# A change to a kernel

A Trainium2 kernel in raw Bass. Each change is traced through the code before it is run; then its result is given, and at the end why.

## The inputs

From the reference program:

~~~python
D_MODEL = 2048
BATCH = 1
SEQ = 512
DEPTH = 1
Q_BLOCK = 128
HEAD_WIDTH = 128
MLA_HEADS = (D_MODEL // 2) // HEAD_WIDTH
MLA_NOPE_DIM = 128
MLA_ROPE_DIM = 64
MLA_V_DIM = 128
MLA_QK_DIM = MLA_NOPE_DIM + MLA_ROPE_DIM
MLA_Q_RANK = 768
MLA_KV_RANK = 512
MLA_WIDTH = MLA_HEADS * MLA_V_DIM
FOX_HEADS = (D_MODEL // 2) // HEAD_WIDTH
FOX_HEAD_DIM = HEAD_WIDTH
FOX_WIDTH = FOX_HEADS * FOX_HEAD_DIM
D_MIX = MLA_WIDTH + FOX_WIDTH
ROPE_THETA = 10000.0
NORM_EPS = 1e-6
IN_SPLITS = (MLA_Q_RANK, MLA_KV_RANK, MLA_ROPE_DIM, MLA_WIDTH,
             FOX_WIDTH, FOX_WIDTH, FOX_WIDTH, FOX_HEADS, FOX_WIDTH)
D_IN = (MLA_Q_RANK + MLA_KV_RANK + MLA_ROPE_DIM + MLA_WIDTH
        + 4 * FOX_WIDTH + FOX_HEADS)
D_MIX_2 = D_MODEL
RMS_EPS = 1e-6
NEG_INF = -1e30
TINY = 1e-30
WIDTH_A = D_MIX_2 // 2
HEAD_DIM_A = 128
N_HEADS_A = WIDTH_A // HEAD_DIM_A
N_KV_A = 2
GROUP_A = N_HEADS_A // N_KV_A
KV_A = N_KV_A * HEAD_DIM_A
CMP_BLOCK = 32
CMP_STRIDE = 16
CMP_HIDDEN = 256
def setup_inputs(seed=0):
    out = dict(first_inputs(seed))
    for name, value in second_inputs(seed + 1).items():
        if name != "x":
            out[name + "_2"] = value
    return out
def setup_inputs(seed=0):
    import zlib
    import numpy as np
    out = dict(_drawn_inputs(seed))
    spreads = {}
    factors = {'g_q_latent': 8.0,
     'g_kv_latent': 7.053,
     'g_post': 4.019,
     'cmp_k_w1_2': 3.95,
     'cmp_k_w2_2': 3.97,
     'cmp_k_pos_2': 8.0,
     'cmp_v_pos_2': 6.965,
     'sinks_2': 27.795,
     'norm_g_2': 8.0,
     'final_g_2': 32.801}
    for name, (base, spread) in spreads.items():
        noise = np.random.default_rng([zlib.crc32(name.encode()), seed]).standard_normal(out[name].shape)
        drawn = base * np.exp(spread * noise) if base else spread * noise
        out[name] = __import__('jax').numpy.asarray(drawn.astype(out[name].dtype))
    for name, factor in factors.items():
        out[name] = (out[name] * factor).astype(out[name].dtype)
    return out
~~~

## The kernel

This version passes the check below. Parts that the changes do not touch are left out, as marked.

~~~python
import math
from contextlib import ExitStack
import concourse.bass as bass
from concourse import mybir
import numpy as np
F32 = mybir.dt.float32
F32R = mybir.dt.float32r
BF16 = mybir.dt.bfloat16
I32 = mybir.dt.int32
ALU = mybir.AluOpType
ACT = mybir.ActivationFunctionType
AX = mybir.AxisListType
S = 512
P = 128
NQ = S // P
D = 2048
KT = D // P
QR_T, KV_T = 6, 4
NHEAD = 8
NPAIR = 8
# ... lines 21 to 24 left out
SLOTS = 4
# ... lines 26 to 31 left out
U_MLA = U_G6 + 4
U_OUT1 = U_MLA + 32
U_CMPIN = U_OUT1 + 12 + 8 * 5
# ... lines 35 to 49 left out
N_MLA = N_G6 + 2
N_OUT1 = N_MLA + 28
# ... lines 52 to 58 left out
PAIRS = (5, 4)
FEWER = (4 * 5, 4 * 9)
# ... lines 61 to 68 left out
WCOL = [0, 256, 512, 768]
BANDED = 896
EARLY = [10, 11, 8, 9, 0, 1, 2, 3, 4, 5, 6, 12, 13, 14, 15, 7]
# ... lines 72 to 78 stand in the diff
MLA_TILES = [6, 4, 4, 3, 3, 6, 4, 4]
FIRST_BANK = {2: 0, 3: 1, 4: 2}
PRE = [32, 32, 32, 0]
SC_FOX, SC_MLA, SC_A, SC_B = 128 ** -0.5, 192 ** -0.5, 128 ** -0.5, 64 ** -0.5
class At:
    def __init__(self, base, lap=0, per=0):
        self.base, self.lap, self.per = base, lap, per
    def __call__(self, more=0):
        return self.base + more + self.lap * self.per if self.per else self.base + more
    def on(self, more):
        return At(self.base + more, self.lap, self.per)
    def slot(self):
        assert self.per % SLOTS == 0
        return self.base % SLOTS
    def round(self):
        fewer = 0 if self.base < U_CMPIN else FEWER[0] if self.base < U_LAST else FEWER[1]
        r = (self.base - fewer) // SLOTS
        return r + self.lap * (self.per // SLOTS) if self.per else r
def lap(h):
    return 16 + 6 * h + (8 if h > 3 else 0)
def conv(w, q, i=0):
    return PAIRS_AT[w] + 8 * q + i
def pair_slot(w, q, i):
    return (conv(w, q, i) + (1 if i == 6 and w == 0 and q == PAIRS[0] - 1 else 0)) % SLOTS
def taken(w, j):
    return OUT_N[w] + j + 1 + (2 if w == 1 and j >= 6 else 0)
# ... lines 105 to 110 left out
def _build(nc, d, ctx):
# ... lines 112 to 114 left out
    def place(name, shape, dtype=F32, offset=None):
        size = int(np.prod(shape[1:])) * (2 if dtype == BF16 else 4)
        if offset is None:
            offset = at["next"]
            at["next"] = offset + -(-size // 32) * 32
        at[name] = offset
        assert offset + size <= base + arena, (name, offset + size - base - arena)
        return nc.alloc_sbuf_tensor_at(name, shape, dtype, offset=offset)
    raw = [place(f"raw{s}", [P, 1024]) for s in range(SLOTS)]
    wh = [place(f"wh{s}", [P, 1024], F32R) for s in range(SLOTS)]
    wl = [place(f"wl{s}", [P, 1024], F32R) for s in range(SLOTS)]
    xh = place("xh", [P, KT, S], F32R)
    xl = place("xl", [P, KT, S], F32R)
    o = place("o", [P, KT, S])
    rb = place("rb", [P, S])
    y = place("y", [P, S])
    yv = place("yv", [P, S])
    e_t = place("e_t", [P, S])
    gate = place("gate", [P, S])
# ... lines 134 to 137 left out
    ones = place("ones", [P, P])
# ... lines 139 to 147 left out
    stage = at["next"]
    acc = place("acc", [P, S], offset=at["prob"])
# ... lines 150 to 152 left out
    def pair(name, shape, offset=None):
# ... lines 154 to 191 left out
    wsum = place("wsum", [P, 1024], offset=stage)
    p1 = place("p1", [P, 256], offset=at["gate"])
    p16 = place("p16", [P, 256], offset=at["gate"] + 1024)
    p15 = place("p15", [P, 256], offset=at["rb"] + 30720)
# ... lines 196 to 202 stand in the diff
    vcp = place("vcp", [96, 2, P], F32R)
    gat = place("gat", [P, NQ, 24])
    kv0 = at["next"]
    def group_kv(g, where):
        def both(name, shape, first, second):
            return place(name + "_h", shape, F32R, first), place(name + "_l", shape, F32R, second)
        end = where + 4352
        last = at["ptl"] + 5120 if g else end + 10240
# ... lines 211 to 239 left out
    def c(name, j=0, w=1):
        return cvec[:, cv[name][0] + j:cv[name][0] + j + w]
    def bank(name):
        return ctx.enter_context(nc.psum_tensor(name, [P, S], F32))
    sb = [bank(f"scores{i}") for i in range(4)]
    pj = [bank(f"strip{i}") for i in range(2)]
    po, px = bank("outputs"), bank("odds")
# ... lines 247 to 254 left out
    def sem(name):
        return ctx.enter_context(nc.semaphore(name))
    raw_full = [sem(f"raw_full{s}") for s in range(SLOTS)]
    w_hi, w_lo, w_used = sem("w_hi"), sem("w_lo"), sem("w_used")
    cvec_in, consts_in, x_in = sem("cvec_in"), sem("consts_in"), [sem(f"x_in{i}") for i in range(9)]
    pos_in, tri_in, tab2_in = sem("pos_in"), sem("tri_in"), sem("tab2_in")
    x_hi, x_lo, sq_done, sq_used = sem("x_hi"), sem("x_lo"), sem("sq_done"), sem("sq_used")
    acc_ready, sum_done, ms_done, rs_done, rb_done = (sem("acc_ready"), sem("sum_done"), sem("ms_done"),
                                                      sem("rs_done"), sem("rb_done"))
    y_done, ev_act, r_done = sem("y_done"), sem("ev_act"), sem("r_done")
# ... lines 265 to 272 left out
    red, tab, lfs, lft, cumd = sem("red"), sem("tab"), sem("lfs"), sem("lft"), sem("cumd")
    lat_act, cumh, cum_out = sem("lat_act"), sem("cumh"), sem("cum_out")
    bias_in, bias_masked = sem("bias_in"), sem("bias_masked")
    xn_in, xn_done, xn_out = sem("xn_in"), sem("xn_done"), sem("xn_out")
    xn_in2 = sem("xn_in2")
    xr1_in, xr1c_in, x_added = sem("xr1_in"), sem("xr1c_in"), [sem(f"x_added{i}") for i in range(4)]
    gad, hact, hdve, hpe, fin, stored = sem("gad"), sem("hact"), sem("hdve"), sem("hpe"), sem("fin"), sem("stored")
    blk_made, blk_hi, blk_lo, hid_turned = sem("blk_made"), sem("blk_hi"), sem("blk_lo"), sem("hid_turned")
    prescaled, fin_pool = sem("prescaled"), sem("fin_pool")
    kraw_in, kr_roped, kr_hi = sem("kraw_in"), sem("kr_roped"), sem("kr_hi")
    scaled, part_done = sem("scaled"), sem("part_done")
    low_out, low_in = sem("low_out"), sem("low_in")
# ... lines 285 to 290 stand in the diff
    diag_done, spread = sem("diag_done"), sem("spread")
    vg_hi, vg_lo = sem("vg_hi"), sem("vg_lo")
    four_done, raw_first, first_hi, first_lo = sem("four_done"), sem("raw_first"), sem("first_hi"), sem("first_lo")
    block = ctx.enter_context(nc.Block())
    @block.sync
    def _(sp):
        sp.dma_start(cvec[:, :n], d["cvec"]).then_inc(cvec_in, 16)
        def x_part(i):
            tiles = slice(X_PARTS[i], X_PARTS[i + 1])
            sp.dma_start(o[:, tiles, :], d["xt"][:, tiles, :]).then_inc(x_in[i], 16)
        def first_unit(u):
            sp.dma_start(raw[u % SLOTS][:, :], d["w"][u, :, :]).then_inc(raw_full[u % SLOTS], 16)
# ... lines 303 to 351 left out
        for hf in range(2):
# ... lines 353 to 360 left out
    def _(g):
# ... lines 362 to 364 left out
        g.wait_ge(x_lo, KT)
        g.dma_start(trif[:, :], d["tri"]).then_inc(tri_in, 16)
        for h in range(NHEAD):
# ... lines 368 to 373 left out
                    w = P * (t + 1)
                    g.dma_start(d["decay"][:, ROW[t]:ROW[t] + w], cum[:, 0:w]).then_inc(cum_out, 16)
                g.wait_ge(cum_out, 16 * NQ)
# ... lines 377 to 386 stand in the diff
        def x_is_added(j):
            g.wait_ge(x_added[j % 4], 16 * (j // 4 + (j % 4 >= ADDED)))
        def xn_store(k0):
            g.dma_start(d["xn"][:, k0:k0 + 4, :], o[:, k0:k0 + 4, :]).then_inc(xn_out, 16)
        for j in range(ADDED, KT):
            if j >= ADDED + 4:
                x_is_added(j - 4)
            g.wait_ge(scaled, j + 1 - ADDED)
            g.dma_start(o[:, j, :], d["xt"][:, j, :], accum_op=ALU.add).then_inc(x_added[j % 4], 16)
            if j == 7:
                g.wait_ge(xn_done, ADDED)
# ... lines 398 to 410 left out
        def residual(j):
            g.dma_start(o[:, j, :], d["xn"][:, j, :]).then_inc(res_in[j // 2 - 2], 16)
# ... lines 413 to 419 left out
        for q_ in range(PAIRS[1]):
# ... lines 421 to 434 left out
        for hf in range(2):
# ... lines 436 to 438 left out
    def three(pe, out, ah, al, bh, bl, first, last, shared=False):
        pe.matmul(out, ah, bh, start=first, stop=False, skip_group_check=shared)
        pe.matmul(out, ah, bl, start=False, stop=False, skip_group_check=shared)
        return pe.matmul(out, al, bh, start=False, stop=last, skip_group_check=shared)
    def unit(pe, u, tiles, out, first, last, operand=(xh, xl), ready=None, free=None, used=True):
# ... lines 444 to 458 left out
    def pe_scores(pe, a, qq, kk, stacked=None):
        plain = stacked is None
        for t in range(NQ):
            keys = slice(0, P * (t + 1))
            mine = slice(P * t, P * t + P)
# ... lines 464 to 476 left out
    def pe_out(pe, a, vv, first=True, last=True, outs_done=None):
# ... lines 478 to 492 left out
    def pe_together(pe, u, n_at, steps, count, order=NATURAL, strips=(0, 1)):
        for j in steps:
            pe.wait_ge(x_lo, count + j + 1)
            for s in strips:
                at_ = At(u + 2 * (j // 8) + s)
                if j % 8 == 0:
                    pe.wait_ge(w_lo, at_(1))
                if j == 0 and n_at + s >= 2:
                    pe.wait_ge(y_done, n_at + s - 1)
                cols = slice(P * (j % 8), P * (j % 8) + P)
                ins = three(pe, pj[(n_at + s) % 2][:, :], wh[at_.slot()][:, cols], wl[at_.slot()][:, cols],
# ... lines 504 to 516 stand in the diff
                        pe.matmul(outs[s][:, :], wh[slot][:, at_ + P * s:at_ + P * s + P], xh[:, j, :],
                                  start=j == 0, stop=False)
                    pe.wait_ge(w_lo, u0 + u + 1)
                    for s in range(4):
                        pe.matmul(outs[s][:, :], wl[slot][:, at_ + P * s:at_ + P * s + P], xh[:, j, :],
                                  start=False, stop=False)
                    pe.wait_ge(x_lo, count + j + 1)
                    for s in range(4):
                        ins = pe.matmul(outs[s][:, :], wh[slot][:, at_ + P * s:at_ + P * s + P], xl[:, j, :],
                                        start=False, stop=False)
                steps = []
            if u == 7:
                steps = [(2 * u + a, s) for s in range(4) for a in range(2)]
            if halved and u == 0:
                pe.wait_ge(first_hi, 1)
                pe.wait_ge(x_hi, 1)
                for s in range(4):
                    pe.matmul(outs[s][:, :], wh[0][:, P * s:P * s + P], xh[:, 0, :], start=True, stop=False)
# ... lines 535 to 537 left out
                pe.wait_ge(x_lo, 1)
                for s in range(4):
                    pe.matmul(outs[s][:, :], wh[0][:, P * s:P * s + P], xl[:, 0, :], start=False, stop=False)
                steps = steps[4:]
            for j, s in steps:
                if s == 0:
                    pe.wait_ge(x_lo, count + j + 1)
                    pe.wait_ge(w_lo, u0 + u + 1)
                cols = slice(512 * (j % 2) + P * s, 512 * (j % 2) + P * s + P)
                ins = three(pe, outs[s][:, :], wh[slot][:, cols], wl[slot][:, cols], xh[:, j, :], xl[:, j, :],
                            j == 0, j == KT - 1)
                if j == KT - 1 and s < 3:
                    ins.then_inc(four_done, 1)
                if j == KT - 1 and s == summed[1]:
                    pe.wait_ge(consts_in, 16 * 5)
                    pe_sum(pe, summed[0])
            ins.then_inc(w_used, 1)
    def pe_values(pe, u0, first):
        for u in range(8):
            slot = (u0 + u) % SLOTS
# ... lines 558 to 560 left out
            if first and u == 0:
                mine = [slice(P * t, P * t + P) for t in range(NQ)]
# ... lines 563 to 573 left out
            for i, (j, t) in enumerate(steps):
# ... lines 575 to 581 left out
                if first and j == KT - 1 and t == 0:
                    pe.wait_ge(consts_in, 16 * 5)
                    pe.wait_ge(sq_used, KT)
                    for t_ in range(NQ):
                        end = pe.matmul(px[:, t_:t_ + 1], acc[:, P * t_:P * t_ + P], ones[:, 0:1], start=t_ == 0,
                                        stop=t_ == NQ - 1, skip_group_check=True)
                    end.then_inc(sum_done, 1)
            ins.then_inc(w_used, 1)
    def pe_sum(pe, i, squares=acc):
        if i == 0:
            pe.wait_ge(sq_used, KT)
# ... lines 593 to 608 stand in the diff
                mine = slice(P * t, P * t + P)
                pe.wait_ge(diag_done, NQ * k_ + t + 1)
                ins = pe.matmul(out[:, mine], ones[:, :], gate[:, mine], start=t == 0, stop=t == NQ - 1,
                                skip_group_check=True)
            ins.then_inc(spread, 1)
    @block.tensor
    def _(pe):
# ... lines 616 to 619 left out
        half(pe, At(8), 0, 0, None, into=po)
        pe_spread(pe, 0, (px,))
        half(pe, At(9), 0, 1, None, into=po)
# ... lines 623 to 638 left out
        def fox_out(h):
            pe.wait_ge(o_done, h)
            for t in range(NQ):
                pe.wait_ge(pt_lo, 4 * h + t + 1)
                cols = slice(COL[t], COL[t] + S - P * t)
                mine = slice(P * (h % 4), P * (h % 4) + P)
# ... lines 645 to 742 left out
        pe.wait_ge(y_done, n0(5))
        with pe.Fori(0, 3) as p:
            mla(p, At(U_MLA + 8, p, 8), At(N_MLA + 7, p, 7), True)
        mla(3, At(U_OUT1), At(N_OUT1), False)
        for steps, strips in ((range(13, 15), (0,)), (range(13, 15), (1,)), (range(15, KT), (0, 1))):
            pe_together(pe, U_OUT1, N_OUT1, steps, 2 * KT - 6, EARLY, strips)
        for s in range(4):
# ... lines 750 to 759 stand in the diff
            ins.then_inc(w_used, 2 if i == 6 else 1)
        def of_x(first, tokens):
# ... lines 762 to 767 stand in the diff
                i = q_ + w * PAIRS[0]
                pe.wait_ge(y_done, taken(w, 2 * q_ + 3) + (3 if w == 1 and q_ == 0 else 0))
                product(w, q_, 0, bx, True, *of_x(0, TOKENS[0]))
# ... lines 771 to 773 left out
                product(w, q_, 2, bz, True, *of_t(0))
                pe.wait_ge(w_part, 3 * i + 1)
                product(w, q_, 3, by, False, *of_t(2))
                pe.wait_ge(w_part, 3 * i + 2)
                product(w, q_, 4, bz, False, *of_x(8, TOKENS[1]))
# ... lines 779 to 797 stand in the diff
            pe.wait_ge(gad, which + 1)
            for m in range(2):
                ins = pe.transpose(sb[2 + which][:, 64 * m:64 * m + 64], hid[:, P * m:P * m + P], ident[0:64, 0:64])
            ins.then_inc(hid_turned, 1)
        def w1_unit(i):
# ... lines 803 to 806 left out
            pe.wait_ge(w_lo, u(1))
# ... lines 808 to 858 left out
        def a_head(h, g_, u, n_):
# ... lines 860 to 862 left out
            for t in range(NQ):
                mine = slice(P * t, P * t + P)
# ... lines 865 to 909 left out
        def b_scores(p):
            for t in range(NQ):
# ... lines 912 to 914 left out
                mine = slice(P * t, P * t + P)
# ... lines 916 to 967 left out
        def odd_strip(j, hf, steps):
            for k_ in steps:
                u = (U_OUT2 + 12, U_LAST)[hf] + 2 * (j - 14) + k_ // 8
                if k_ % 8 == 0:
                    pe.wait_ge(w_lo, u + 1)
                cols = slice(P * (k_ % 8), P * (k_ % 8) + P)
                s = u % SLOTS
                ins = three(pe, last_bank[hf][j - 14][:, 0:256], wh[s][:, cols], wl[s][:, cols],
                            xh[:, k_, ENDING[hf]], xl[:, k_, ENDING[hf]], k_ == 0, k_ == KT - 1)
                if hf == 0 and k_ % 8 == 7:
                    ins.then_inc(w_used, 1)
# ... lines 979 to 985 stand in the diff
                                stop=hf == 0 and t == mine[1], skip_group_check=True)
            if hf == 1:
                pe.wait_ge(ev_act, N_OUT2 - 4 + KT + 4)
                for t in mine:
                    ins = pe.matmul(px[:, t:t + 1], e_t[:, P * t:P * t + P], ones[:, 0:1], start=False,
                                    stop=t == mine[1], skip_group_check=True)
            ins.then_inc(sum_done, 1)
        def half_spread(hf, banks):
            for out in banks:
                for t in range(2):
                    pe.wait_ge(diag_done, 2 * NQ + 2 * hf + t + 1)
                    c0 = 256 * (1 - hf) + P * t
                    ins = pe.matmul(out[:, P * t:P * t + P], ones[:, :], gate[:, c0:c0 + P], start=t == 0, stop=t == 1,
                                    skip_group_check=True)
# ... lines 1000 to 1012 left out
    def act_hi(a, u, cols=1024, used=None):
        s = u.slot()
        a.wait_ge(raw_full[s], (u.round() + 1) * 16)
        if u.per or u.base >= SLOTS:
            a.wait_ge(w_used, u(1 - SLOTS) if used is None else used)
        a.activation(wh[s][:, :cols], raw[s][:, :cols], ACT.Copy).then_inc(w_hi, 1)
# ... lines 1019 to 1042 left out
    def act_rms(a, i):
        a.wait_ge(ms_done, i + 1)
        a.activation(nrt[:, :], nrm[:, :], ACT.Ln)
        a.drain()
        a.activation(nrt[:, :], nrt[:, :], ACT.Exp, scale=-0.5).then_inc(rs_done, 1)
    def act_root(a, i, c0=0, c1=NQ):
        a.wait_ge(ms_done, i + 1)
        a.activation(nms[:, c0:c1], nm[:, c0:c1], ACT.Sqrt).then_inc(rs_done, 1)
    @block.scalar
    def _(a):
# ... lines 1053 to 1131 left out
        def two_strips(u, evac, more=()):
# ... lines 1133 to 1187 left out
        u0 = At(U_MLA)
# ... lines 1189 to 1261 left out
        def square_of(w, j, done=None):
            out_square(taken(w, j if done is None else done) - 1, o[:, j, :])
# ... lines 1264 to 1284 left out
        def part_square(j, h, done, n_):
            a.wait_ge(done, n_)
            a.activation(e_t[:, TOKENS[h]], o[:, j, TOKENS[h]], ACT.Square).then_inc(ev_act, 1)
# ... lines 1288 to 1329 left out
        def strip_pairs(w):
            for q_ in range(PAIRS[w]):
                bx, _, _ = pair_banks(w, q_)
# ... lines 1333 to 1341 left out
                a.wait_ge(y_done, taken(w, j - 1))
                a.activation(p1[:, :], bx[:, 0:256], ACT.Copy).then_inc(p1_out, 1)
                pair_hi(w, q_, 4)
                if q_ > 0:
                    a.wait_ge(r_done, taken(w, j - 2))
# ... lines 1347 to 1350 left out
                    last_tile(w, 0)
                    last_tile(w, 1)
                if w == 1 and q_ == PAIRS[1] - 2:
# ... lines 1354 to 1389 stand in the diff
            a.activation(blkp[i // 2][:, 16 * (i % 2):16 * (i % 2) + 16, 0:64], blk[:, :, :], ACT.Copy).then_inc(blk_hi, 1)
        def key_part(i):
            act_part(a, N_KV + i, kvg[i // 2][("ks", "kw")[i % 2]][0][:, :], y[:, :])
# ... lines 1393 to 1405 left out
        def hidden_hi(which):
            a.wait_ge(hid_turned, which + 1)
            a.activation(hidp[0][:, which, :, :], sb[2 + which][:, 0:P].rearrange("p (m c) -> p m c", m=2), ACT.Copy,
                         scale=0.5).then_inc(hact, 1)
# ... lines 1410 to 1431 left out
        a.activation(gat[:, :, :], px[:, :].rearrange("p (t d) -> p t d", t=NQ)[:, :, 0:24], ACT.Tanh,
                     scale=0.5).then_inc(ev_act, 1)
# ... lines 1434 to 1445 left out
        def a_head(h, g_, u, n_, last):
# ... lines 1447 to 1449 left out
            for t in range(NQ):
                ins = a.activation(pc[:, t, :], pc[:, t, :], ACT.Exp, bias=nms[:, 4 + t:5 + t],
                                   scale=SC_A, accum_out=lsum[:, 4 + t:5 + t])
# ... lines 1453 to 1483 left out
        def b_pair(p, u, n_, steps):
# ... lines 1485 to 1490 left out
            for hh in range(2):
                snk = cvec[:, bass.ds(p + (cv["sinks"][0] + 8 * hh), 1)]
                for t in range(NQ):
                    w = P if t == 0 else 2 * P
                    cols = slice(BANDED * hh + WROW[t], BANDED * hh + WROW[t] + w)
                    a.activation(prob[:, cols], prob[:, cols], ACT.Exp, bias=nms[:, 4 * hh + t:4 * hh + t + 1],
                                 scale=SC_B, accum_out=lsum[:, 4 * hh + t:4 * hh + t + 1])
# ... lines 1498 to 1519 left out
        a.wait_ge(w_used, U_OUT2 - 1)
# ... lines 1521 to 1524 left out
        for j in range(2):
            act_hi(a, At(U_OUT2 + 4 + j))
        a.wait_ge(o_done, 32)
# ... lines 1528 to 1539 stand in the diff
        a.wait_ge(r_done, N_OUT2 + KT + 2)
# ... lines 1541 to 1548 stand in the diff
        v_.wait_ge(w_hi, u(1))
        v_.tensor_tensor(wl[s][:, :cols], raw[s][:, :cols], wh[s][:, :cols].bitcast(F32), ALU.subtract)\
          .then_inc(w_lo, 1)
    def take(v_, n_, bank_, used, times, dst, done=w_used):
        v_.drain()
        v_.wait_ge(done, used)
        src = pj[bank_] if isinstance(bank_, int) else bank_
        v_.tensor_tensor(dst, src[:, :], times[:, :], ALU.mult).then_inc(y_done, 1)
    def take_rope(v_, bank_, used, cos_, sin_, half_, dst, rows=P, done=w_used):
        v_.drain()
        v_.wait_ge(done, used)
# ... lines 1560 to 1573 left out
    def rest_v(v_, n_, pr, src=px):
# ... lines 1575 to 1581 left out
    def maxima(v_, i, scale, biased=False):
# ... lines 1583 to 1591 left out
    def divide(v_, i, times=None, tile_done=None, tiles=NQ):
        v_.drain()
        v_.wait_ge(p_exp, 4 * i + 4)
        ins = v_.reciprocal(rinv[:, 0:4], lsum[:, 0:4])
# ... lines 1596 to 1622 left out
    def rms_ms(v_, i, width):
        v_.drain()
        v_.wait_ge(sum_done, i + 1)
        v_.tensor_scalar(nrm[:, :], px[:, :], 1.0 / width, EPS, ALU.mult, ALU.add).then_inc(ms_done, 1)
    def rms_rb(v_, i, dst):
        v_.drain()
        v_.wait_ge(rs_done, i + 1)
        v_.tensor_tensor(e_t[:, :], nrt[:, :], nrt[:, :], ALU.mult)
        v_.drain()
        v_.scalar_tensor_tensor(e_t[:, :], e_t[:, :], -0.5, nrm[:, :], ALU.mult, ALU.mult)
        v_.drain()
        v_.scalar_tensor_tensor(dst[:, :], e_t[:, :], 1.5, nrt[:, :], ALU.add, ALU.mult).then_inc(rb_done, 1)
        v_.drain()
    def token_rms(v_, i, c0=0, c1=NQ):
        r0, r1 = rinv[:, c0:c1], rinv[:, 4 + c0:4 + c1]
        v_.wait_ge(sum_done, i + 1)
        v_.tensor_scalar(nm[:, c0:c1], px[:, c0:c1], 1.0 / D, EPS, ALU.mult, ALU.add).then_inc(ms_done, 1)
        v_.wait_ge(rs_done, i + 1)
        v_.reciprocal(r0, nms[:, c0:c1])
        v_.drain()
        v_.tensor_tensor(r1, r0, r0, ALU.mult)
        v_.drain()
        v_.scalar_tensor_tensor(r1, r1, -0.5, nm[:, c0:c1], ALU.mult, ALU.mult)
        v_.drain()
        v_.scalar_tensor_tensor(r1, r1, 1.5, r0, ALU.add, ALU.mult)
        v_.drain()
        for t in range(c0, c1):
            v_.tensor_scalar(gate[:, P * t:P * t + P], ident[:, :], rinv[:, 4 + t:5 + t], None, ALU.mult)\
              .then_inc(diag_done, 1)
    @block.vector
    def _(v_):
# ... lines 1654 to 1788 left out
        def two_strips(u, evac, more=()):
# ... lines 1790 to 1819 left out
        for first, laps, into in ((0, 3, acc), (3, 1, sq[0])):
# ... lines 1821 to 1855 left out
        def mla_take(k_, used, first=False):
# ... lines 1857 to 1872 left out
        n0, u0 = At(N_MLA), At(U_MLA)
# ... lines 1874 to 1901 left out
        def mla(p, u, n_, steps, first=False):
# ... lines 1903 to 1973 left out
        def squared(w, j):
            add_square(taken(w, j) - 4 * w)
# ... lines 1976 to 1994 left out
        def pair_lo(w, q, i):
# ... lines 1996 to 1998 left out
            slot = pair_slot(w, q, i)
# ... lines 2000 to 2005 left out
        def first_sum(w, q):
            loaded(w, q, 0)
            loaded(w, q, 2)
            v_.tensor_tensor(wsum[:, :], pair_raw(w, 0)[:, :], pair_raw(w, 2)[:, :], ALU.subtract).then_inc(s_made, 1)
        def second_sum(w, q):
            v_.drain()
            loaded(w, q, 3)
            v_.tensor_tensor(pair_raw(w, 0)[:, :], pair_raw(w, 3)[:, :], wsum[:, :], ALU.subtract).then_inc(s_made, 1)
        def third_sum(w, q):
            v_.tensor_tensor(pair_raw(w, 2)[:, :], pair_raw(w, 2)[:, :], pair_raw(w, 3)[:, :], ALU.add)\
              .then_inc(s_made, 1)
        def fourth_sum(w, q):
            v_.drain()
# ... lines 2019 to 2024 stand in the diff
            v_.tensor_tensor(acc[:, TOKENS[h]], acc[:, TOKENS[h]], e_t[:, TOKENS[h]], ALU.add).then_inc(r_done, 1)
        def odd_out(j):
            v_.wait_ge(w_used, U_OUT2 + 14 + 2 * j)
            v_.wait_ge(res_in[5], 16)
            dst = o[:, 14 + j, TOKENS[1]]
            v_.tensor_tensor(dst, sb[2 + j][:, 0:256], dst, ALU.add).then_inc(y_done, 1)
# ... lines 2031 to 2096 left out
        def strip_pairs(w):
            for q_ in range(PAIRS[w]):
                bx, bz, by = pair_banks(w, q_)
                j = 6 + 2 * q_
                i = q_ + w * PAIRS[0]
                more = q_ < PAIRS[w] - 1
# ... lines 2103 to 2118 left out
                v_.tensor_tensor(p15[:, :], bz[:, 0:256], p1[:, :], ALU.add).then_inc(w_part, 1)
# ... lines 2120 to 2124 left out
                v_.wait_ge(w_used, conv(w, q_, 4))
                if w == 1:
                    v_.wait_ge(res_in[1 + q_], 32)
                    v_.wait_ge(r_added, 3 * q_ + 3)
                whole_part(w, o[:, j + 1, TOKENS[1]], by, p15, w_part)
                if more:
# ... lines 2131 to 2142 stand in the diff
                whole_part(w, o[:, j + 1, TOKENS[0]], by, p1, y_done)
# ... lines 2144 to 2150 stand in the diff
            v_.wait_ge(w_used, conv(1, q, 8))
            v_.tensor_tensor(o[:, j, TOKENS[0]], pair_banks(1, q)[0][:, 0:256], o[:, j, TOKENS[0]], ALU.add)\
# ... lines 2153 to 2192 stand in the diff
        new_rest(4)
        square_in(3, KT)
        for j in range(5, KT):
            if j + 4 < KT:
                scale_tile(j + 4)
            new_rest(j)
            square_in(j - 1, KT)
            if j in (6, 8, 10, 12):
                lo(v_, At(U_CMPIN + j // 2 + 1))
# ... lines 2202 to 2209 stand in the diff
        lo(v_, At(U_CMPIN + 9))
        def take_cmp(j):
            b = sb[j]
            used, done = (j + 1, four_done) if j < 3 else (U_CMPIN + 8, w_used)
# ... lines 2214 to 2217 left out
            v_.drain().then_inc(r_done, 1)
# ... lines 2219 to 2407 left out
        def b_pair(p, u, n_, steps, next_out=False):
# ... lines 2409 to 2473 left out
        last = NPAIR - 2
# ... lines 2475 to 2495 left out
        def last_evac(j):
            v_.wait_ge(part_done, j + 1)
            dst = o[:, 14 + j, TOKENS[0]]
            v_.tensor_tensor(dst, last_bank[1][j][:, 0:256], dst, ALU.add).then_inc(y_done, 1)
# ... lines 2500 to 2502 left out
        squared_half(0, N_OUT2 - 4 + KT + 2)
        v_.wait_ge(rb_done, 5)
        scale_out(0)
        v_.wait_ge(res_in[5], 32)
        last_evac(0)
# ... lines 2508 to 2515 stand in the diff
    from concourse.bass_utils import run_bass_kernel_spmd
    a = {k_: np.asarray(v_) for k_, v_ in inputs.items()}
    f = np.float32
# ... lines 2519 to 2540 left out
        for part in (4, 5, 8):
# ... lines 2542 to 2569 left out
        for part in (3, 5):
# ... lines 2571 to 2586 left out
    both = [np.concatenate([64 * p + r(64), 64 * (p + 8) + r(64)]) for p in range(NPAIR)]
# ... lines 2588 to 2593 left out
    first = U_OUT2 - FEWER[0]
# ... lines 2595 to 2598 left out
    part = r(P)
# ... lines 2600 to 2640 left out
~~~

## The check

Each version is built for the chip and then run in the instruction-level simulator with its race detector on. The run must end, and the outputs must be finite and agree with the reference within bounds. A version can fail by a data race, a semaphore race, a deadlock, NaN or inf, wrong values, a read of memory that it has not written, or a refusal by the build. The simulator fills memory that was never written with NaN and refuses most reads of bytes that still belong to an earlier tile.

## Change 1, to the kernel above

~~~diff
--- before.py
+++ after.py
@@ -72,7 +72,7 @@
 NATURAL = list(range(KT))
 X_PARTS = [0, 1, 2, 4, 6, 8, 10, 12, 14, KT]
 POOL_TILES = 5
-WARM_FIRST, WARM_MID, ADDED = 4, 2, 3
+WARM_FIRST, ADDED, HALVED = 4, 4, 3
 STORES = ((5, 7), (7, 9), (0, 2), (9, 11), (11, 13), (2, 4), (13, 15), (4, 5), (15, 16))
 TOKENS = (slice(0, 256), slice(256, 512))
 ENDING = (TOKENS[1], TOKENS[0])
@@ -196,7 +196,7 @@
     assert at["e_t"] == at["rb"] + 6144 and at["gate"] == at["rb"] + 8192 and at["prob"] == at["rb"] + 10240
     assert at["ptl"] + 6144 == at["rb"] + 30720
     xr1 = place("xr1", [P, 2, S], offset=at["y"])
-    xr1c = place("xr1c", [P, 1, S], offset=stage + 8192)
+    xr1c = place("xr1c", [P, 2, S], offset=stage + 8192)
     at["next"] = stage
     cos2 = place("cos2", [P, S])
     sin2 = place("sin2", [P, S])
@@ -285,6 +285,8 @@
     warm = sem("warm")
     t_made, t_hi, t_lo, t4_hi, t4_lo = sem("t_made"), sem("t_hi"), sem("t_lo"), sem("t4_hi"), sem("t4_lo")
     c12_out = sem("c12_out")
+    late_sq, late_added = sem("late_sq"), sem("late_added")
+    xn_late, late_hi, late_lo = sem("xn_late"), sem("late_hi"), sem("late_lo")
     res_in, r_added = [sem(f"res_in{i}") for i in range(6)], sem("r_added")
     s_made, p1_out, w_part = sem("s_made"), sem("p1_out"), sem("w_part")
     blk_zero = sem("blk_zero")
@@ -377,10 +379,9 @@
             g.wait_ge(bias_in, 16 * (h + 1))
             g.dma_start(mfox[:, :], d["decay"][h:h + 1, :].to_broadcast((P, CAUSAL)), accum_op=ALU.add)\
              .then_inc(bias_masked, 16)
-        g.wait_ge(w_used, conv(0, PAIRS[0] - 1, 5))
+        g.wait_ge(w_used, conv(0, PAIRS[0] - 1, 4))
         g.dma_start(xr1[:, :, :], d["xt"][:, 0:2, :]).then_inc(xr1_in, 16)
-        g.dma_start(xr1c[:, :, :], d["xt"][:, 2:3, :]).then_inc(xr1c_in, 16)
-        g.wait_ge(w_used, conv(0, PAIRS[0] - 1, 6))
+        g.dma_start(xr1c[:, :, :], d["xt"][:, 2:4, :]).then_inc(xr1c_in, 16)
         g.dma_start(cos2[:, :], d["cos_a"]).then_inc(tab2_in, 16)
         g.dma_start(sin2[:, :], d["sin_a"]).then_inc(tab2_in, 16)
         g.memset(blk[:, :, :], 0.0).then_inc(blk_zero, 1)
@@ -504,13 +505,13 @@
                             xh[:, order[j], :], xl[:, order[j], :], j == 0, j == KT - 1)
                 if j % 8 == 7:
                     ins.then_inc(w_used, 1)
-    def pe_four(pe, u0, count, outs, summed, halved=False):
-        for u in range(8):
+    def pe_four(pe, u0, count, outs, summed, halved=False, done=0):
+        for u in range(done // 2, 8):
             steps = [(2 * u + a, s) for a in range(2) for s in range(4)]
             slot = (u0 + u) % SLOTS
             if not halved and u < 7:
                 pe.wait_ge(w_hi, u0 + u + 1)
-                for j in (2 * u, 2 * u + 1):
+                for j in range(max(2 * u, done), 2 * u + 2):
                     at_ = 512 * (j % 2)
                     pe.wait_ge(x_hi, count + j + 1)
                     for s in range(4):
@@ -593,16 +594,12 @@
         else:
             pe.wait_ge(acc_ready, i)
         pe.matmul(px[:, :], ones[:, :], squares[:, :], start=True, stop=True).then_inc(sum_done, 1)
-    def pe_token_sums(pe, i, squared):
-        pe.wait_ge(acc_ready, i)
-        for t in range(NQ):
-            pe.matmul(px[:, t:t + 1], acc[:, P * t:P * t + P], ones[:, 0:1], start=t == 0, stop=False,
-                      skip_group_check=True)
-        pe.wait_ge(ev_act, squared)
-        for t in range(NQ):
-            ins = pe.matmul(px[:, t:t + 1], e_t[:, P * t:P * t + P], ones[:, 0:1], start=False, stop=t == NQ - 1,
-                            skip_group_check=True)
-        ins.then_inc(sum_done, 1)
+    def pe_half_spread(pe, k_, out, h):
+        for t in (2 * h, 2 * h + 1):
+            mine = slice(P * t, P * t + P)
+            pe.wait_ge(diag_done, NQ * k_ + 2 * (1 - h) + t % 2 + 1)
+            ins = pe.matmul(out[:, mine], ones[:, :], gate[:, mine], start=t == 2, stop=t == 1, skip_group_check=True)
+        ins.then_inc(spread, 1)
     def pe_spread(pe, k_, banks):
         for out in banks:
             for t in range(NQ):
@@ -750,10 +747,12 @@
             half(pe, At(U_OUT1 + 4 + s), N_OUT1 + s // 2, s % 2, None, into=sb[s // 2])
         for s in range(4):
             half(pe, At(U_OUT1 + 8 + s), N_OUT1 + s // 2, s % 2, N_OUT1 + 1 + s // 2)
-        def product(w, q, i, out, first, bh, bl):
+        def product(w, q, i, out, first, bh, bl, between=None):
             pe.wait_ge(w_lo, conv(w, q, 8 if i == 6 else i + 1))
             slot = pair_slot(w, q, i)
             for k_ in range(8):
+                if k_ == 4 and between is not None:
+                    between()
                 cols = slice(P * k_, P * k_ + P)
                 ins = three(pe, out[:, 0:256], wh[slot][:, cols], wl[slot][:, cols], bh(k_), bl(k_),
                             first and k_ == 0, k_ == 7, True)
@@ -762,6 +761,14 @@
             return lambda k_: xh[:, first + k_, tokens], lambda k_: xl[:, first + k_, tokens]
         def of_t(j):
             return lambda k_: th[k_][:, j, :], lambda k_: tl[k_][:, j, :]
+        def late_sums():
+            pe.wait_ge(acc_ready, 3)
+            for t in (2, 3):
+                ins = pe.matmul(px[:, t:t + 1], acc[:, P * t:P * t + P], ones[:, 0:1], start=t == 2, stop=t == 3,
+                                skip_group_check=True)
+            ins.then_inc(sum_done, 1)
+        def late_spread():
+            pe_half_spread(pe, 1, po, 1)
         def strip_pairs(w):
             for q_ in range(PAIRS[w]):
                 bx, bz, by = pair_banks(w, q_)
@@ -779,19 +786,42 @@
                 pe.wait_ge(w_part, 3 * i + 3)
                 if q_ == 0:
                     pe.wait_ge(t4_lo, 2 * w + 2)
-                product(w, q_, 5, by, False, *of_x(0, TOKENS[1]))
+                last = w == 0 and q_ == PAIRS[0] - 1
+                product(w, q_, 5, by, False, *of_x(0, TOKENS[1]), between=late_sums if last else None)
                 pe.wait_ge(p1_out, i + 1)
                 if w == 1 and q_ == PAIRS[1] - 1:
                     half_sums(0)
-                product(w, q_, 6, bx, False, *of_x(8, TOKENS[0]))
+                product(w, q_, 6, bx, False, *of_x(8, TOKENS[0]), between=late_spread if last else None)
         strip_pairs(0)
-        pe_token_sums(pe, 3, N_OUT1 + KT)
-        for i in range(2):
-            pe.matmul(sb[3][:, :], ones[:, :], acc[:, :], start=True, stop=True)
-        pe_spread(pe, 1, (po,))
-        for i in range(WARM_MID):
-            pe.matmul(px[:, :], ones[:, :], gate[:, :], start=True, stop=True)
-        pe_four(pe, U_CMPIN, 3 * KT - 6, sb, summed=(4, 0))
+        pe.wait_ge(acc_ready, 4)
+        for t in range(2):
+            pe.matmul(px[:, t:t + 1], acc[:, P * t:P * t + P], ones[:, 0:1], start=t == 0, stop=False,
+                      skip_group_check=True)
+        pe.wait_ge(ev_act, N_OUT1 + KT)
+        for t in range(2):
+            ins = pe.matmul(px[:, t:t + 1], e_t[:, P * t:P * t + P], ones[:, 0:1], start=False, stop=t == 1,
+                            skip_group_check=True)
+        ins.then_inc(sum_done, 1)
+        pe.wait_ge(y_done, N_OUT1 + KT)
+        pe.wait_ge(w_lo, U_CMPIN + 2)
+        for h, hi_done, lo_done, before in ((1, late_hi, late_lo, 0), (0, x_hi, x_lo, 3 * KT - 6)):
+            for j in range(HALVED):
+                slot, at_ = (U_CMPIN + j // 2) % SLOTS, 512 * (j % 2)
+                tile = xh[:, j, TOKENS[h]], xl[:, j, TOKENS[h]]
+                pe.wait_ge(hi_done, before + j + 1)
+                for part in (wh, wl):
+                    for s in range(4):
+                        pe.matmul(sb[s][:, TOKENS[h]], part[slot][:, at_ + P * s:at_ + P * s + P], tile[0],
+                                  start=h == 1 and j == 0 and part is wh, stop=False, skip_group_check=True)
+                if h == 1 and j == 1:
+                    pe_half_spread(pe, 1, po, 0)
+                pe.wait_ge(lo_done, before + j + 1)
+                for s in range(4):
+                    ins = pe.matmul(sb[s][:, TOKENS[h]], wh[slot][:, at_ + P * s:at_ + P * s + P], tile[1],
+                                    start=False, stop=False, skip_group_check=True)
+                if h == 0 and j == 1:
+                    ins.then_inc(w_used, 1)
+        pe_four(pe, U_CMPIN, 3 * KT - 6, sb, summed=(5, 0), done=HALVED)
         for s in range(8):
             half(pe, At(U_KV + s), N_KV + s // 2, s % 2, (N_KV - 4 if s < 4 else N_KV - 1 + s // 2))
         def turn_hidden(which):
@@ -979,7 +1009,7 @@
                 elif k_ == KT - 1:
                     ins.then_inc(part_done, 1)
         def half_sums(hf):
-            pe.wait_ge(acc_ready, 5 + hf)
+            pe.wait_ge(acc_ready, 6 + hf)
             mine = (2, 3) if hf == 0 else (0, 1)
             for t in mine:
                 ins = pe.matmul(px[:, t:t + 1], acc[:, P * t:P * t + P], ones[:, 0:1], start=t == mine[0],
@@ -1354,36 +1384,61 @@
                     for k_ in range(POOL_TILES):
                         a.activation(o[:, k_, :], o[:, k_, :], ACT.Copy, scale=c("g_fin", k_)).then_inc(prescaled, 1)
                     a.activation(nms[:, 8:9], c("invf"), ACT.Sqrt)
+                if w == 0 and q_ == PAIRS[0] - 1:
+                    a.wait_ge(w_part, 3 * q_ + 3)
+                    a.activation(e_t[:, TOKENS[1]], o[:, 15, TOKENS[1]], ACT.Square).then_inc(late_sq, 1)
+                    a.wait_ge(late_added, 1)
+                    a.wait_ge(c12_out, PAIRS[0])
+                    a.activation(e_t[:, TOKENS[1]], o[:, 14, TOKENS[1]], ACT.Square).then_inc(late_sq, 1)
                 if w == 1 and q_ == PAIRS[1] - 1:
                     part_square(13, 1, w_part, 3 * (PAIRS[0] + q_) + 3)
                     a.wait_ge(r_done, N_OUT2 + 15)
                     part_square(12, 1, c12_out, PAIRS[0] + PAIRS[1])
                 pair_hi(w, q_ + 1, 0)
+                if w == 0 and q_ == PAIRS[0] - 1:
+                    act_root(a, 3, 2, 4)
                 pair_hi(w, q_ + 1, 1)
         before_pairs(0)
         strip_pairs(0)
-        square_of(0, KT - 1, KT - 2)
-        act_hi(a, At(U_CMPIN + 2), used=conv(0, PAIRS[0] - 1, 6))
-        a.wait_ge(r_done, N_OUT1 + KT - 1)
-        a.activation(e_t[:, TOKENS[1]], o[:, KT - 2, TOKENS[1]], ACT.Square)
+        a.wait_ge(late_added, 2)
+        part_square(15, 0, y_done, taken(0, 14))
+        a.wait_ge(r_done, taken(0, 14))
         a.wait_ge(w_used, conv(0, PAIRS[0] - 1, 8))
         a.activation(e_t[:, TOKENS[0]], pair_banks(0, PAIRS[0] - 1)[0][:, 0:256], ACT.Square).then_inc(ev_act, 1)
         first_block(PAIRS[0] - 1)
-        act_root(a, 3)
-        act_hi(a, At(U_CMPIN + 3))
-        for j in range(KT):
-            if j < ADDED:
-                a.wait_ge(xn_done, j + 1)
-            else:
-                a.wait_ge(x_added[j % 4], 16 * (j // 4 + (j % 4 >= ADDED)))
-            a.activation(xh[:, j, :], o[:, j, :], ACT.Copy, scale=c("g_2", j)).then_inc(x_hi, 1)
+        def tile_hi(j):
+            a.wait_ge(xn_done, j + 1)
+            tokens = TOKENS[0] if j < HALVED else slice(0, S)
+            a.activation(xh[:, j, tokens], o[:, j, tokens], ACT.Copy, scale=c("g_2", j)).then_inc(x_hi, 1)
+        def tile_square(j):
             if j >= 2:
                 a.wait_ge(sq_used, KT + j - 1)
             a.activation(sq[j % 2][:, :], o[:, j, :], ACT.Square).then_inc(sq_done, 1)
+        def late_tile(j):
+            a.wait_ge(xn_late, j + 1)
+            a.activation(xh[:, j, TOKENS[1]], o[:, j, TOKENS[1]], ACT.Copy, scale=c("g_2", j)).then_inc(late_hi, 1)
+        late_tile(0)
+        late_tile(1)
+        act_root(a, 4, 0, 2)
+        act_hi(a, At(U_CMPIN + 2))
+        late_tile(2)
+        act_hi(a, At(U_CMPIN + 3))
+        tile_hi(0)
+        tile_hi(1)
+        tile_square(0)
+        tile_hi(2)
+        tile_square(1)
+        tile_hi(3)
+        tile_square(2)
+        tile_square(3)
+        for j in range(ADDED, KT):
+            a.wait_ge(x_added[j % 4], 16 * (j // 4 + (j % 4 >= ADDED)))
+            a.activation(xh[:, j, :], o[:, j, :], ACT.Copy, scale=c("g_2", j)).then_inc(x_hi, 1)
+            tile_square(j)
             if j in (5, 7, 9, 11):
                 act_hi(a, At(U_CMPIN + (j + 3) // 2))
         act_hi(a, At(U_CMPIN + 8))
-        act_rms(a, 4)
+        act_rms(a, 5)
         act_hi(a, At(U_CMPIN + 9))
         def blocks_hi(i):
             a.wait_ge(blk_made, i + 1)
@@ -1528,12 +1583,12 @@
         out_hi([15])
         before_pairs(1)
         strip_pairs(1)
-        act_root(a, 5, 2, 4)
+        act_root(a, 6, 2, 4)
         act_hi(a, At(U_END - 2))
         act_hi(a, At(U_END - 1))
         a.wait_ge(r_done, N_OUT2 + KT)
         part_square(13, 0, y_done, taken(1, 12))
-        a.wait_ge(spread, 3)
+        a.wait_ge(spread, 4)
         a.activation(rb[:, TOKENS[1]], po[:, 0:256], ACT.Copy).then_inc(rb_done, 1)
         a.wait_ge(r_done, N_OUT2 + KT + 1)
         part_square(12, 0, y_done, taken(1, 13))
@@ -1541,8 +1596,8 @@
         odd_square(0, 0, N_OUT2 + KT + 1)
         a.wait_ge(r_done, N_OUT2 + KT + 3)
         odd_square(1, 0, N_OUT2 + KT + 2)
-        act_root(a, 6, 0, 2)
-        a.wait_ge(spread, 5)
+        act_root(a, 7, 0, 2)
+        a.wait_ge(spread, 6)
         a.activation(rb[:, TOKENS[0]], sb[2][:, 0:256], ACT.Copy).then_inc(rb_done, 1)
     def lo(v_, u, cols=1024):
         s = u.slot()
@@ -2019,6 +2074,10 @@
             loaded(w, q, 1)
             v_.tensor_tensor(pair_raw(w, 2)[:, :], pair_raw(w, 1)[:, :], pair_raw(w, 0)[:, :], ALU.subtract)\
               .then_inc(s_made, 1)
+        def late_square(n_):
+            v_.drain()
+            v_.wait_ge(late_sq, n_)
+            v_.tensor_tensor(acc[:, TOKENS[1]], acc[:, TOKENS[1]], e_t[:, TOKENS[1]], ALU.add).then_inc(late_added, 1)
         def squared_half(h, n_):
             v_.drain()
             v_.wait_ge(ev_act, n_)
@@ -2131,12 +2190,19 @@
                     first_sum(w, q_ + 1)
                 elif w == 1:
                     squared_half(1, taken(1, 12) - 4)
+                else:
+                    late_square(1)
                 v_.wait_ge(w_used, conv(w, q_, 5))
                 whole_part(w, o[:, j, TOKENS[1]], bz, p16, c12_out)
                 if w == 1 and not more:
                     squared_half(1, taken(1, 13) - 4)
                     v_.drain().then_inc(acc_ready, 1)
+                if w == 0 and not more:
+                    late_square(2)
+                    v_.drain().then_inc(acc_ready, 1)
                 pair_lo(w, q_ + 1, 0)
+                if w == 0 and not more:
+                    token_rms(v_, 3, 2, 4)
                 if more:
                     second_sum(w, q_ + 1)
                 v_.wait_ge(w_used, conv(w, q_, 6))
@@ -2144,7 +2210,7 @@
                 if more:
                     third_sum(w, q_ + 1)
                 elif w == 1:
-                    token_rms(v_, 5, 2, 4)
+                    token_rms(v_, 6, 2, 4)
                 pair_lo(w, q_ + 1, 1)
         def first_block(q):
             j = 6 + 2 * q
@@ -2153,40 +2219,62 @@
               .then_inc(y_done, 1)
         before_pairs(0, out1)
         strip_pairs(0)
-        squared(0, KT - 2)
+        squared_half(0, taken(0, 14))
         v_.drain().then_inc(acc_ready, 1)
         v_.drain().then_inc(r_done, 1)
-        lo(v_, At(U_CMPIN + 2))
-        token_rms(v_, 3)
-        lo(v_, At(U_CMPIN + 3))
-        v_.wait_ge(spread, 2)
         def scale_tile(j):
             ins = v_.scalar_tensor_tensor(o[:, j, :], o[:, j, :], c("g_post", j), po[:, :], ALU.mult, ALU.mult)
             if j >= ADDED:
                 ins.then_inc(scaled, 1)
-        def residual(j):
+        def residual(j, tokens=slice(0, S), done=xn_done):
             v_.drain()
             v_.wait_ge(xr1_in if j < 2 else xr1c_in, 16)
-            v_.tensor_tensor(o[:, j, :], o[:, j, :], xr1[:, j, :] if j < 2 else xr1c[:, 0, :], ALU.add)\
-              .then_inc(xn_done, 1)
+            from_ = xr1 if j < 2 else xr1c
+            v_.tensor_tensor(o[:, j, tokens], o[:, j, tokens], from_[:, j % 2, tokens], ALU.add).then_inc(done, 1)
+        def scale_half(j, h):
+            v_.scalar_tensor_tensor(o[:, j, TOKENS[h]], o[:, j, TOKENS[h]], c("g_post", j), po[:, TOKENS[h]],
+                                    ALU.mult, ALU.mult)
+        def late_start(j):
+            scale_half(j, 1)
+            residual(j, TOKENS[1], xn_late)
+        def late_rest(j):
+            v_.wait_ge(late_hi, j + 1)
+            v_.scalar_tensor_tensor(xl[:, j, TOKENS[1]], o[:, j, TOKENS[1]], c("g_2", j),
+                                    xh[:, j, TOKENS[1]].bitcast(F32), ALU.mult, ALU.subtract).then_inc(late_lo, 1)
+        def early_start(j):
+            scale_half(j, 0)
+            residual(j, TOKENS[0])
+        def early_rest(j):
+            v_.wait_ge(x_hi, 3 * KT - 6 + j + 1)
+            v_.scalar_tensor_tensor(xl[:, j, TOKENS[0]], o[:, j, TOKENS[0]], c("g_2", j),
+                                    xh[:, j, TOKENS[0]].bitcast(F32), ALU.mult, ALU.subtract).then_inc(x_lo, 1)
         def new_rest(j):
             x_rest(j, o[:, j, :], c("g_2", j), 3 * KT - 6)
-        scale_tile(0)
-        residual(0)
-        scale_tile(1)
-        residual(1)
+        v_.wait_ge(spread, 2)
+        late_start(0)
+        late_start(1)
+        late_rest(0)
+        token_rms(v_, 4, 0, 2)
+        late_rest(1)
+        late_start(2)
+        v_.wait_ge(spread, 3)
+        scale_tile(4)
+        early_start(0)
+        late_rest(2)
+        scale_tile(5)
+        early_start(1)
+        early_rest(0)
+        early_start(2)
+        early_rest(1)
         scale_tile(3)
-        new_rest(0)
-        scale_tile(2)
-        residual(2)
-        new_rest(1)
-        scale_tile(4)
-        new_rest(2)
+        residual(3)
+        early_rest(2)
+        scale_tile(6)
+        lo(v_, At(U_CMPIN + 2))
+        new_rest(3)
         v_.wait_ge(sq_done, KT + 2)
         v_.tensor_tensor(acc[:, :], sq[0][:, :], sq[1][:, :], ALU.add).then_inc(sq_used, 2)
-        scale_tile(5)
-        scale_tile(6)
-        new_rest(3)
+        lo(v_, At(U_CMPIN + 3))
         scale_tile(7)
         square_in(2, KT)
         scale_tile(8)
@@ -2202,8 +2290,8 @@
         square_in(KT - 1, KT)
         v_.drain().then_inc(acc_ready, 1)
         lo(v_, At(U_CMPIN + 8))
-        rms_ms(v_, 4, D)
-        rms_rb(v_, 4, rb)
+        rms_ms(v_, 5, D)
+        rms_rb(v_, 5, rb)
         v_.wait_ge(tab2_in, 32)
         v_.tensor_tensor(cos2[:, :], cos2[:, :], rb[:, :], ALU.mult)
         v_.tensor_tensor(sin2[:, :], sin2[:, :], rb[:, :], ALU.mult)
@@ -2508,8 +2596,8 @@
         squared_half(0, N_OUT2 - 4 + KT + 3)
         v_.drain().then_inc(acc_ready, 1)
         last_evac(1)
-        token_rms(v_, 6, 0, 2)
-        v_.wait_ge(spread, 4)
+        token_rms(v_, 7, 0, 2)
+        v_.wait_ge(spread, 5)
         scale_out(1)
 def kernel(**inputs):
     import concourse.bacc as bacc
~~~

### Trace

1. The hunks, in order.
- Constants: `ADDED` 3→4, `HALVED` = 3, `WARM_MID` removed.
- `xr1c` grows to [P, 2, S] at `stage + 8192`.
- New semaphores `late_sq`, `late_added`, `xn_late`, `late_hi`, `late_lo`.
- GpSimd: the first wait drops to `conv(0, 4, 4)`; `xr1c` loads xt tiles 2:4; the `conv(0, 4, 6)` wait before `cos2`, `sin2`, `blk` is removed.
- `pe_four` gains `done`.
- `pe_token_sums` replaced by `pe_half_spread` (`po`, `gate`, `diag_done`, `spread`).
- `product` gains `between`; `late_sums` (`px`, `acc_ready`, `sum_done`) and `late_spread` run in the last pair of w = 0.
- PE: early-half sums, then half-token matmuls into `sb[0..3]` for tiles 0..2.
- `acc_ready`, `spread`, rms indices after this point rise by 1.
- ScalarE: late squares into `e_t[:, TOKENS[1]]`, `act_root(a, 3, 2, 4)`, `late_tile`, `tile_hi`, `tile_square`.
- VectorE: `late_square`, split `token_rms`, half scale, residual and rest steps.

2. Meaning of `conv` counts on `w_used`. With q = 4 and B = `conv(0, 4, 0)`, VectorE waits `conv(w, q_, 4)` before reading `by` after product 3, so product i done gives B + i + 1; product 6 adds 2, giving B + 8. GpSimd's three DMAs and memset now start after product 3. Before, `xr1`/`xr1c` followed product 4 and `cos2`/`sin2`/`blk` product 5.

3. What do these DMAs overwrite? `at["next"] = stage` puts `cos2` at stage..+2048 and `sin2` at +2048..+4096, exactly the 4096 bytes of `wsum`. `wsum` is written by `first_sum` and read by `second_sum`; inside `strip_pairs` both run only `if more` for q+1, that is during q = 3. The later sums of pair 4 use `pair_raw` and follow on VectorE, and product 3 of q = 4 waits on `w_lo` from VectorE's later `pair_lo`, so the printed readers of `wsum` precede the load. Products 5 and 6 take `of_x`, not `of_t`; product 4 also takes `of_x(8, TOKENS[1])`, and product 3 is the last `of_t` user. That fits B + 4 if `th`/`tl` lie under these buffers; their placement is left out.

4. `xr1c` now spans stage + 8192..+12288 bytes. The placements of `blk` and of most other buffers after `sin2` are left out, so an overlap with `blk` or others cannot be established from the printed lines. `xr1` sits on `y`,`yv` (rb+2048..6144), below `e_t` at rb+6144; earlier users of `y` in the pair phase are not printed.

5. `acc_ready`, `sum_done`, `ms_done`, `rs_done`. Old: the increment after `strip_pairs(0)` made `acc_ready` 3. New: the one after `late_square(2)` makes 3 (`late_sums` waits 3), the one after `squared_half(0, ...)` makes 4 (PE waits 4), the next makes 5 (`summed=(5, 0)`), and `half_sums` waits 6, 7. `late_sums` makes `sum_done` 4, matching `token_rms(v_, 3, 2, 4)`; `act_root(a, 3, ...)` waits `ms_done` 4; indices 4, 5, 6, 7 follow in step.

6. `diag_done`. `token_rms(3, 2, 4)` gives 5, 6 for t = 2, 3; `pe_half_spread(1, po, 1)` waits 4+0+0+1 = 5 and 6. `token_rms(4, 0, 2)` gives 7, 8; h = 0 waits 4+2+1 = 7, 8. Total stays 8, so `half_spread`'s `2 * NQ + ...` is unmoved. `spread` reaches 2 then 3, and later waits rise by one.

7. Could `gate` writes hit `p1`/`p16`? `p16` is gate columns 256..511, the range of t = 2, 3. Its VectorE reader `whole_part(..., p16, c12_out)` precedes `token_rms`, with drains between. `p1` (columns 0..255) is read in `whole_part(..., by, p1, y_done)`, and `token_rms(4, 0, 2)` comes after drains. PE's read of gate[256:512] needs only `diag_done`. Closed.

8. PSUM written-bits. The Trainium skill, "PSUM — Partial Sum Buffer", states that a first matmul clears bits over the whole bank, and that a later one without the flag overwrites where bits are clear. `po`: `start=t == 2` clears; t = 3, 0, 1 land on clear, disjoint columns. `sb[s]`: start only at h = 1, j = 0, `wh`; h = 0, j = 0 overwrites clear columns 0:256; `pe_four` starts at u = 1 with `range(max(2, 3), 4)` = tile 3, `start=j == 0` false, which on the chip accumulates by the written bits. All 16 tiles are covered once.

9. Does `pe_half_spread(pe, 1, po, 0)` write `po` while VectorE reads it? `late_start(0)`, `(1)` read `po[:, 256:]` before `token_rms(4, 0, 2)`, whose drains precede `diag_done` 7. But `late_start(2)` follows `token_rms`: VectorE order is `token_rms(v_, 4, 0, 2)`, `late_rest(1)`, `late_start(2)`, `v_.wait_ge(spread, 3)`.

10. Follow both sides. PE at h = 1, j = 1: after the eight matmuls, it waits `diag_done` 7, writes `po[:, 0:128]`, waits 8, writes `po[:, 128:256]`, increments `spread` to 3. VectorE after incrementing `diag_done` 8 waits only `late_hi` ≥ 2 in `late_rest(1)`, already met since ScalarE ran `late_tile(1)` before `act_root(a, 4, 0, 2)`. Then `scale_half(2, 1)` reads `po[:, 256:512]` on all 128 partitions. No wait on `spread` 3 precedes it, and PE's matmuls wait on nothing VectorE emits after that read (`late_lo` 2 is waited after the spread). `po` is one [P, 512] fp32 bank. The same skill page states that a TensorE write and a VectorE read on one bank and quadrant collide even at disjoint columns. The columns differ, so the fault is a bank conflict, not a byte overlap; the two accesses are unordered and close in time.

11. Deadlock in the last pair? `late_sums` inside product 5 needs `late_square(2)`, which needs ScalarE's second square after `c12_out` 5, from product 4 (B + 5). `late_square(1)` needs `w_part` 15, from product 3. Product 6 waits `w_lo` B + 8, given by `pair_lo(w, q_ + 1, 0)`, which stands before `token_rms`; its ScalarE half `pair_hi(w, q_ + 1, 0)` waits on a `w_used` count in lines left out. `late_spread` needs `rs_done` 4 from `act_root`, after that `pair_hi`. No cycle is visible.

12. `xh`/`xl` tiles 0..2, tokens 256:512, are overwritten by `late_tile`; product 5 reads them. ScalarE waits B + 8 before `late_tile(0)`. `late_rest` follows `late_hi`. Ordered.

13. `e_t`. Second late square waits `late_added` 1; `part_square(15, 0, ...)` waits `late_added` 2; the last square waits `r_done` `taken(0, 14)`, an increment attached to the add itself. The first late write to `e_t` waits `w_part` 15; where the add before it stands on VectorE is left out. `ev_act` gains two increments, as before; `r_done` gains two on VectorE, as `squared` plus drain did.

14. `ADDED` = 4: `scaled` order is tiles 4, 5, 6, 7, 8; `scale_tile(3)` gives none; `x_added` waits 16·(j // 4). `xn_done` reaches 4 through tiles 0..3. `tile_square(0)` follows `tile_hi(0)` (`xn_done` 1) and `late_tile` waits. Removing `lo` before `pe.wait_ge(w_lo, U_CMPIN + 2)` is harmless: units +0, +1 come from `pair_lo`.

15. Weighing. Counts, bits and cycles close on the printed lines. One pair remains unordered: PE's h = 0 spread writing bank `po` against `late_start(2)` reading it, a bank conflict present in the ordering on every schedule. The early GpSimd loads and larger `xr1c` could add a race, resting on unprinted placements. The run is expected to fail with a data race; a pass needs the detector to accept disjoint columns.

Verdict before the run: it fails with a data race (chance of passing: 27 in 100).

### Result

The version failed with a data race.

~~~text
PsumBankConflict: PSUM bank conflict (core 0): PE WRITE(outputs) and the earlier DVE READ(outputs) both use PSUM bank 6, partitions 0-31, and nothing orders them: the earlier instruction is DVE instruction #955 and engine PE is only synchronized with DVE instructions through #952.
Prior Instruction I-12361 : DVE TensorScalarPtr out=[dt.float32@o_63_set+1280:[[8192, 128], [1, 256]]] in=[dt.float32@o_63_set+1280:[[8192, 128], [1, 256]], dt.float32@cvec_77_set+28:[[256, 128], [1, 1]], dt.float32@outputs_set+256:[[512, 128], [1, 256]]] op0=AluOpType.mult reverse0=False op1=AluOpType.mult reverse1=False apply_transpose=False is_tensor_scalar_addr=False is_scalar_tensor_tensor=True is_tensor_tensor_scan=False negate_second_output=False 
Current Instruction I-5157 :  PE Matmult wait:S[diag_done]>=7 out=[dt.float32@outputs_set:[[512, 128], [1, 128]]] in=[dt.float32@gate_68_set:[[512, 128], [1, 128]], dt.float32@ones_73_set:[[128, 128], [1, 128]]] start_tensor_calc=False stop_tensor_calc=False tile_size=(128, 128) tile_position=(0, 0) 
~~~

## Why change 1 failed

Another version passed the same check. Against the failing version (the hunks that bear on the fault; 2 others are left out):

~~~diff
--- before.py
+++ after.py
@@ -594,10 +594,17 @@
         else:
             pe.wait_ge(acc_ready, i)
         pe.matmul(px[:, :], ones[:, :], squares[:, :], start=True, stop=True).then_inc(sum_done, 1)
-    def pe_half_spread(pe, k_, out, h):
-        for t in (2 * h, 2 * h + 1):
+    def pe_late_spread(pe, out):
+        for t in (2, 3):
             mine = slice(P * t, P * t + P)
-            pe.wait_ge(diag_done, NQ * k_ + 2 * (1 - h) + t % 2 + 1)
+            pe.wait_ge(diag_done, NQ + t - 1)
+            ins = pe.matmul(out[:, mine], ones[:, :], gate[:, mine], start=t == 2, stop=t == 3, skip_group_check=True)
+        ins.then_inc(spread, 1)
+    def pe_whole_spread(pe, out):
+        for t in (2, 3, 0, 1):
+            mine = slice(P * t, P * t + P)
+            if t < 2:
+                pe.wait_ge(diag_done, NQ + 3 + t)
             ins = pe.matmul(out[:, mine], ones[:, :], gate[:, mine], start=t == 2, stop=t == 1, skip_group_check=True)
         ins.then_inc(spread, 1)
     def pe_spread(pe, k_, banks):
@@ -768,7 +775,7 @@
                                 skip_group_check=True)
             ins.then_inc(sum_done, 1)
         def late_spread():
-            pe_half_spread(pe, 1, po, 1)
+            pe_late_spread(pe, po)
         def strip_pairs(w):
             for q_ in range(PAIRS[w]):
                 bx, bz, by = pair_banks(w, q_)
@@ -814,7 +821,7 @@
                         pe.matmul(sb[s][:, TOKENS[h]], part[slot][:, at_ + P * s:at_ + P * s + P], tile[0],
                                   start=h == 1 and j == 0 and part is wh, stop=False, skip_group_check=True)
                 if h == 1 and j == 1:
-                    pe_half_spread(pe, 1, po, 0)
+                    pe_whole_spread(pe, pj[0])
                 pe.wait_ge(lo_done, before + j + 1)
                 for s in range(4):
                     ins = pe.matmul(sb[s][:, TOKENS[h]], wh[slot][:, at_ + P * s:at_ + P * s + P], tile[1],
@@ -822,6 +829,7 @@
                 if h == 0 and j == 1:
                     ins.then_inc(w_used, 1)
         pe_four(pe, U_CMPIN, 3 * KT - 6, sb, summed=(5, 0), done=HALVED)
+        pe.wait_ge(scaled, KT - ADDED)
         for s in range(8):
             half(pe, At(U_KV + s), N_KV + s // 2, s % 2, (N_KV - 4 if s < 4 else N_KV - 1 + s // 2))
         def turn_hidden(which):
@@ -2223,7 +2231,7 @@
         v_.drain().then_inc(acc_ready, 1)
         v_.drain().then_inc(r_done, 1)
         def scale_tile(j):
-            ins = v_.scalar_tensor_tensor(o[:, j, :], o[:, j, :], c("g_post", j), po[:, :], ALU.mult, ALU.mult)
+            ins = v_.scalar_tensor_tensor(o[:, j, :], o[:, j, :], c("g_post", j), pj[0][:, :], ALU.mult, ALU.mult)
             if j >= ADDED:
                 ins.then_inc(scaled, 1)
         def residual(j, tokens=slice(0, S), done=xn_done):
@@ -2232,8 +2240,8 @@
             from_ = xr1 if j < 2 else xr1c
             v_.tensor_tensor(o[:, j, tokens], o[:, j, tokens], from_[:, j % 2, tokens], ALU.add).then_inc(done, 1)
         def scale_half(j, h):
-            v_.scalar_tensor_tensor(o[:, j, TOKENS[h]], o[:, j, TOKENS[h]], c("g_post", j), po[:, TOKENS[h]],
-                                    ALU.mult, ALU.mult)
+            v_.scalar_tensor_tensor(o[:, j, TOKENS[h]], o[:, j, TOKENS[h]], c("g_post", j),
+                                    (pj[0], po)[h][:, TOKENS[h]], ALU.mult, ALU.mult)
         def late_start(j):
             scale_half(j, 1)
             residual(j, TOKENS[1], xn_late)
~~~

The message pairs a PE matmul into `outputs` columns 0:128, waiting `diag_done>=7`, with a VectorE read of `outputs_set+256`. The matmul is t = 0 of `pe_half_spread(pe, 1, po, 0)`: 4 + 2 + 0 + 1 = 7. The read has `out` at `o_63_set+1280` = 2·512 + 256, tile 2 at tokens 256:512, so it is `scale_half(2, 1)` in `late_start(2)`. VectorE makes `diag_done` 7 in `token_rms(v_, 4, 0, 2)` (#952), then issues the eighth increment, `late_rest(1)` and that read (#955). PE waits on nothing later before it writes. The columns are disjoint but the bank is one. The rule comes from the Trainium skill, "PSUM — Partial Sum Buffer": two engines on one bank and quadrant collide even at disjoint columns. In the first kernel `pe_spread(pe, 1, (po,))` finished before any read, held by `v_.wait_ge(spread, 2)`.

The repair sends the second spread to another bank, `pe_whole_spread(pe, pj[0])`. In this phase `po` is then written only by `pe_late_spread`, before `spread` 2. `scale_tile` and `scale_half(j, 0)` read `pj[0]` after `v_.wait_ge(spread, 3)`. `pe.wait_ge(scaled, KT - ADDED)` likely holds later strip writes off `pj[0]` until 12 scalings finish. This is a cure. On a chip (not run), an overlap would raise `PSUM_COLLISION` and could corrupt the read.

The trace in hindsight. Steps 9 and 10 decided it: they found `late_start(2)` reading `po` with no wait between it and the h = 0 spread, and the message names that pair, with `diag_done` 7 as counted in step 6. Two steps hold slips that did not affect the verdict. Step 2 counts three GpSimd DMAs, but there are four: `xr1`, `xr1c`, `cos2` and `sin2`. Step 11 credits `w_lo` B + 8 to `pair_lo(w, q_ + 1, 0)`, but B + 8 is `U_CMPIN`, and that call serves unit `U_CMPIN`, as step 14 says, so it gives B + 9; product 6's count comes earlier. Steps 3, 4, 11 and 13 rested on left-out lines. The printed hunks of the passing version leave the earlier GpSimd wait `conv(0, PAIRS[0] - 1, 4)`, the larger `xr1c` and the late `e_t` squares untouched; two hunks are left out, so the pass clears these only if those hunks do not change them. The doubt in step 15 is settled: the detector refuses disjoint columns of one bank.

To carry over. When a change splits a PSUM result by columns so that TensorE writes one half while another engine reads the other, check that the halves lie in different banks or that a semaphore orders every read against every write of that bank.
